# A change to a kernel

A Trainium2 kernel in raw Bass. Each change is traced through the code before it is run; then its result is given, and at the end why.

## The inputs

From the reference program:

~~~python
D_MODEL = 1024
BATCH = 1
SEQ = 256
DEPTH = 1
CTX_LEN = 256
GRID_W = 64
A_HEADS = 4
A_DK = 128
A_DV = 128
A_KW = A_HEADS * A_DK
A_VW = A_HEADS * A_DV
A_CHUNK = 64
B_GROUPS = 4
B_GW = 128
B_W = B_GROUPS * B_GW
B_CHUNK = 2 * GRID_W
D_FF = -(-8 * D_MODEL // (3 * 256)) * 256
N_MOD = 6
EPS = 1e-6
CTX_STATE_COLS = 2 * A_KW + A_VW
SPLIT_IDX = (A_KW, 2 * A_KW, 2 * A_KW + A_VW, 3 * A_KW + A_VW, 3 * A_KW + 2 * A_VW,
             3 * A_KW + 2 * A_VW + B_W, 3 * A_KW + 2 * A_VW + 2 * B_W,
             3 * A_KW + 2 * A_VW + 2 * B_W + D_MODEL)
IN_COLS = 3 * A_KW + 2 * A_VW + 2 * B_W + 2 * D_MODEL
DEPTH_2 = 2
GLA_HEADS = 4
GLA_DK = 128
GLA_DV = 256
GLA_GATE_RANK = 16
GLA_GATE_TAU = 16.0
GLA_CHUNK = 64
GLA_PROJ = GLA_HEADS * (2 * GLA_DK + 2 * GLA_DV) + GLA_GATE_RANK
SWA_HEADS = 16
SWA_KV_HEADS = 4
SWA_GROUP = SWA_HEADS // SWA_KV_HEADS
SWA_HEAD_DIM = 64
SWA_WINDOW = 128
SWA_BLOCK = 128
ROT_DIM = SWA_HEAD_DIM // 4
ROPE_THETA = 500000.0
def setup_inputs(seed=0):
    out = dict(first_inputs(seed))
    for name, value in second_inputs(seed + 1).items():
        if name != "x":
            out[name + "_2"] = value
    return out
def setup_inputs(seed=0):
    import zlib
    import numpy as np
    out = dict(_drawn_inputs(seed))
    spreads = {}
    factors = {'ctx': 6.684,
     'c_ctx': 8.0,
     'b_mod': 3.808,
     'g_norm_a': 3.344,
     'ln_v_g': 5.54,
     'ln_v_b': 8.0,
     'b_s': 3.652,
     'norm_g_2': 3.778,
     'gla_b_g2_2': 4.394,
     'gla_norm_g_2': 7.933,
     'kv_mod_b_2': 6.692,
     'kv_norm_g_2': 8.0,
     'swa_sinks_2': 64.0,
     'final_norm_g_2': 8.841}
    for name, (base, spread) in spreads.items():
        noise = np.random.default_rng([zlib.crc32(name.encode()), seed]).standard_normal(out[name].shape)
        drawn = base * np.exp(spread * noise) if base else spread * noise
        out[name] = __import__('jax').numpy.asarray(drawn.astype(out[name].dtype))
    for name, factor in factors.items():
        out[name] = (out[name] * factor).astype(out[name].dtype)
    return out
~~~

## The kernel

This version passes the check below. Parts that the changes do not touch are left out, as marked.

~~~python
from contextlib import ExitStack
import numpy as np
from concourse import bass, mybir
D, T, P, KT = 1024, 256, 128, 8
FF = 2816
FT = FF // P
HEADS, CHUNK, NCH = 4, 64, 4
RING = 4
SLOT = 2048
EXPERTS, PH, TOPK = 16384, 8, 16
EPS = 1e-6
PAIRS = EXPERTS // (2 * P)
# ... lines 13 to 30 left out
        self.sems = sems
# ... lines 32 to 35 left out
    def skip(self, name, n):
        self.seen[name] = self.seen.get(name, 0) + n
    def more(self, name, n=1):
        self.skip(name, n)
        return self.value(name, self.seen[name])
    def refill(self, name):
        self.fills[name] = self.fills.get(name, 0) + 1
        return self.fills[name] > 1
    def freed(self, name):
        return self.value(name, self.fills[name] - 1)
    def stepped(self):
        self.steps += 1
        return self.value("dve_step", self.steps)
# ... lines 49 to 68 left out
def build(nc, a, out):
    f32, u32, i32 = mybir.dt.float32, mybir.dt.uint32, mybir.dt.int32
    ALU, ACT, AX = mybir.AluOpType, mybir.ActivationFunctionType, mybir.AxisListType
    MUL, ADD, SUB = ALU.mult, ALU.add, ALU.subtract
    ctx = ExitStack()
    with ctx:
        def sb(name, shape, dt=f32):
            return ctx.enter_context(nc.sbuf_tensor(name, shape, dt))
        ctx_at = -(-nc.sbuf_base // 32) * 32
        ctxT = sb("ctxT", [P, KT, T])
        h_at = nc.sbuf_base
        H = sb("H", [P, KT, 2 * T])
        ring_at = nc.sbuf_base
        ring = sb("ring", [P, RING, SLOT])
        xT = sb("xT", [P, KT, T])
# ... lines 84 to 97 left out
        lbs = sb("lbs", [P, 2, 8])
        nrm_at = nc.sbuf_base
        nrm = sb("nrm", [P, 2, T])
# ... lines 101 to 106 stand in the diff
            return vec[:, VEC[name][0]:VEC[name][1]]
        def C(name):
# ... lines 109 to 118 left out
        def kt(ap, k=KT):
            return ap.rearrange("p (k t) -> p k t", k=k)
        mod_pair = H[:, :, :].rearrange("p k t -> p (k t)").rearrange("p (s c) -> p s c", s=2)
        hT = H[:, :, :].rearrange("p k t -> p (k t)")[:, 0:KT * T].rearrange("p (k t) -> p k t", k=KT)
        hT2 = H[:, :, :].rearrange("p k t -> p (k t)")[:, KT * T:2 * KT * T].rearrange("p (k t) -> p k t", k=KT)
        Hc, Hx = H[:, :, 0:T], H[:, :, T:2 * T]
        ident, ones, iota = C("ident"), C("ones"), C("iota")
        BK = [ctx.enter_context(nc.psum_tensor(f"bank{i}", [P, 512], f32)) for i in range(8)]
        NAMES = (["consts_in", "x_in", "ctx_in", "mix_in", "sub_in", "wgl_in", "pos_in", "wg2_in", "cact", "act_step", "dve_step",
                  "mod_acc", "mod_quad", "mod_used", "mod_v", "mod_turn", "mod_bank", "proj", "turn", "bank4", "bank5", "sq", "ms", "var", "std", "h",
                  "q_hi", "q_lo", "hi", "split", "lb", "gate", "gates_f", "logf", "expo", "exps", "lin_in",
                  "scores", "masked", "dstate", "state", "o_sum", "o_bank0", "o_bank1", "osq", "oms", "ovar", "ostd", "odiag", "orep",
                  "o_done", "wctx", "s0", "s0_in", "vln", "sgu", "merged", "rows", "y_out", "out_done", "trig",
# ... lines 132 to 138 stand in the diff
        M1 = cut([("fg0", 2048), ("fg1", 2048), ("cum0", 2048), ("cum1", 2048),
# ... lines 140 to 148 left out
        xin_hi = nc.alloc_sbuf_tensor_at("xin_hi", [P, 2, SLOT], f32r, offset=arena_at + 4 * 4096)
# ... lines 150 to 158 left out
        M4 = cut([("kS", 1024), ("vS", 512), ("vP", 2048), ("cosT", 256), ("sinT", 256), ("qS", 2048), ("tR", 512),
# ... lines 160 to 166 left out
        yN = arena[:, 0:2048].rearrange("p (a d) -> p a d", a=2)
# ... lines 168 to 174 left out
        hP = M5["hP"].rearrange("p (k t) -> p k t", k=KT)
# ... lines 176 to 187 left out
        def peer_sections(l):
            queries = [(a["peer_wq"][l], PH, "q_lo", 1)]
# ... lines 190 to 196 stand in the diff
                    + [(a["w_in"], 9, "proj", 2), (a["w_mod"], 2, "mod_acc", 1), (a["w_in"], 5, "proj", 2)]
# ... lines 198 to 211 left out
        for dram, panels, signal, _ in SECTIONS:
# ... lines 213 to 221 left out
        for _, panels, signal, _ in SECTIONS:
# ... lines 223 to 227 left out
        for _, panels, signal, per in SECTIONS:
# ... lines 229 to 259 left out
        def _(sync):
# ... lines 261 to 268 stand in the diff
            def load(src):
                nonlocal n
                if n >= RING:
# ... lines 272 to 277 stand in the diff
                    sync.dma_start(mix_in, a["mix"]).then_inc(sems["mix_in"], 16)
            for dram, panels, signal, per in SECTIONS:
# ... lines 280 to 314 left out
                sync.wait_ge(sems["proj"], total["proj"] + BLOCKS)
# ... lines 316 to 338 left out
        def _(pe):
# ... lines 340 to 342 left out
            def next_panel():
                n = panel[0]
                pe.wait_ge(sems[f"loaded{n % RING}"], e.more(f"loaded{n % RING}", 16))
                panel[0] += 1
                return slot(n)
# ... lines 348 to 353 left out
            def mod_first(panels):
                pe.wait_ge(sems["cact"], e.more("cact"))
                if e.refill("mod_bank"):
                    pe.wait_ge(sems["mod_bank"], e.freed("mod_bank"))
                done = []
                def turned():
                    n = done[-1]
                    pe.wait_ge(sems["mod_row"], len(done))
                    for c in range(2 * n, 2 * n + 2):
                        mm(BK[6][:, 2 * c:2 * c + 2], mod_rows[0:2, c * P:(c + 1) * P], ident[0:2, 0:2], start=True, stop=True)
                def own_turned(x):
                    pe.wait_ge(sems["mod_v"], x + 1)
                    for j in range(2):
                        for s in range(2):
                            c = 2 * (2 * OWN[x] + j) + s
                            last = mm(BK[6][:, c:c + 1], own_sums[:, x, s, j * P:(j + 1) * P], ones[:, 0:1], start=True, stop=True)
                    return last
                for n in range(panels):
                    if n in OWN:
                        e.skip(f"loaded{panel[0] % RING}", 16)
                        panel[0] += 1
                        continue
                    w = next_panel().rearrange("p (k c) -> p k c", k=KT)
                    q = len(done)
                    for k in range(KT):
                        last = mm(BK[q % 4][0:2, 0:2 * P], cact[:, k:k + KT + 1:KT], w[:, k, :], start=(k == 0), stop=(k == KT - 1))
                    last.then_inc(sems["mod_acc"], 1)
                    if q:
                        turned()
# ... lines 383 to 388 stand in the diff
            def mod_between(n):
                for _ in range(n):
                    e.skip(f"loaded{panel[0] % RING}", 16)
                    panel[0] += 1
            def mod_fold(panels):
                if e.refill("mod_bank"):
                    pe.wait_ge(sems["mod_bank"], e.freed("mod_bank"))
                pe.wait_ge(sems["mod_quad"], e.more("mod_quad", panels))
# ... lines 397 to 400 left out
            def turn_over(times):
                name = f"bank{4 + e.tile % 2}"
                if e.fills.get(name):
# ... lines 404 to 417 stand in the diff
                for n in range(panels):
                    w = next_panel().rearrange("p (k c) -> p k c", k=ks)
                    for j in range(tiles):
                        bank = ring_bank()
                        for k in range(ks):
                            if first and n == 0 and j == 0:
                                fresh(k, int(first), name)
                            last = mm(bank[:, 0:width], w[:, k, j * P:(j + 1) * P], rhs(k), start=(k == 0), stop=(k == ks - 1))
                        last.then_inc(sems["proj"], 1)
# ... lines 427 to 433 left out
                        last.then_inc(sems["proj"], 1)
# ... lines 435 to 466 left out
            def lin_out(m, h, dirs, E, vcols, s0):
# ... lines 468 to 482 left out
                for x in range(E):
                    for d in range(dirs):
                        qd = kt(m[f"qd{d}"] if dirs == 2 else m["qi0"], 4)
                        for r in range(NCH):
# ... lines 487 to 493 left out
                            last = mm(o[:, x * T + c * CHUNK:x * T + (c + 1) * CHUNK], st[:, x * P:(x + 1) * P],
                                      qd[:, h, c * CHUNK:(c + 1) * CHUNK], start=False, stop=(r == NCH - 1),
                                      skip_group_check=True)
# ... lines 497 to 513 left out
            def lin_spread(diag):
                pe.wait_ge(sems["odiag"], e.more("odiag"))
                for n in range(8):
# ... lines 517 to 526 stand in the diff
                pe.wait_ge(sems["sub_in"], e.more("sub_in", 16))
                qT = M5["qT"].rearrange("p (s t) -> p s t", s=16)
                sel = M5["sel"].rearrange("p (b r n) -> p b r n", b=2, r=3)
                def rank_bank(n):
                    if e.refill(f"rank_bank{n % 4}"):
                        pe.wait_ge(sems[f"rank_bank{n % 4}"], e.freed(f"rank_bank{n % 4}"))
# ... lines 533 to 558 left out
                    last.then_inc(sems["proj"], 1)
# ... lines 560 to 580 left out
                            last.then_inc(sems["proj"], 1)
# ... lines 582 to 625 left out
                    last.then_inc(sems["rows" if j else "w_free0"], 1)
# ... lines 627 to 638 left out
                    value_rows(j % 2, False, j == 3)
                for r in range(2):
# ... lines 641 to 648 stand in the diff
                proj_cols(1, lambda k: H[:, k, :], 2 * T, first=(2 if n == 0 else 0))
                mod_between(2)
            for _ in range(2):
# ... lines 652 to 667 left out
                        last.then_inc(sems["proj"], 1)
# ... lines 669 to 671 left out
                        pe.wait_ge(sems["xin_hi"], 2 * (p - XF) + 2)
                        if p == XF:
                            pe.wait_ge(sems["x_hi"], 2)
                            pe.wait_ge(sems["x_lo"], 2)
# ... lines 676 to 682 left out
                            pe.wait_ge(sems["xin_lo"], p - XF + 1)
# ... lines 684 to 686 left out
                    last.then_inc(sems["proj"], 1)
# ... lines 688 to 773 left out
                        last.then_inc(sems["proj"], 1)
                pe.wait_ge(sems["up_hi"], 2 * p + 2)
                if p == 0:
                    pe.wait_ge(sems["up_lo"], 1)
# ... lines 778 to 787 left out
                            pe.wait_ge(sems["up_lo"], p + 1)
# ... lines 789 to 795 left out
            def down(n, j, d, a_, b_):
                w = wd_split[:, n % 2, a_, :].rearrange("p (j d) -> p j d", j=2)
                return mm(BK[d // 2][:, d % 2 * T:(d % 2 + 1) * T], w[:, j, d * P:(d + 1) * P], hf_split[:, b_, 2 * n + j, :],
                          start=(n == j == a_ == b_ == 0 and d % 2 == 0), stop=(n == FT // 2 - 1 and j == 1 and a_ == 1),
                          skip_group_check=True)
            for n in range(FT // 2 - 1):
                next_panel()
                pe.wait_ge(sems["hf_lo"], n + 1)
                for j in range(2):
                    pe.wait_ge(sems["wd_hi"], 2 * n + j + 1)
                    for a_, b_ in ((0, 0), (0, 1), (1, 0)):
                        if a_ == 1:
                            pe.wait_ge(sems["wd_lo"], 2 * n + j + 1)
                        for d in range(KT):
                            last = down(n, j, d, a_, b_)
                last.then_inc(sems["rows"], 1)
# ... lines 812 to 814 left out
            pe.wait_ge(sems["hf_lo"], FT // 2)
            pe.wait_ge(sems["wd_hi"], FT)
            pe.wait_ge(sems["wd_lo"], FT)
            for d in range(KT):
                for j in range(2):
                    for a_, b_ in ((0, 0), (0, 1), (1, 0)):
                        last = down(FT // 2 - 1, j, d, a_, b_)
                if d % 2:
                    last.then_inc(sems["down"] if d < 7 else sems["rows"], 1)
# ... lines 824 to 831 stand in the diff
            turn_over(4)
# ... lines 833 to 860 left out
                    last.then_inc(sems["proj"], 1)
# ... lines 862 to 882 left out
            og_tiles(4)
# ... lines 884 to 890 stand in the diff
            def kq_tile(m, h):
                if m % 2 == 0:
                    kq_panel[0] = next_panel().rearrange("p (k c) -> p k c", k=KT)
# ... lines 894 to 898 left out
                last.then_inc(sems["proj"], 1)
            def rot(n, back):
                pe.wait_ge(*e.tile_out(back))
                src = kS[:, n, :] if n < 4 else qS[:, n - 4, :]
# ... lines 903 to 914 left out
                last.then_inc(sems["proj"], 1)
# ... lines 916 to 920 left out
            def att_scores(h):
# ... lines 922 to 927 left out
                    pe.wait_ge(sems["att_sfree"], e.more("att_sfree"))
                mm(b[:, 0:P], q[:, 0:P], kS[r, g, 0:P], start=True, stop=True)
                mm(b[:, P:3 * P], q[:, P:2 * P], kS[r, g, 0:2 * P], start=True, stop=True).then_inc(sems["att_s"], 1)
            def att_out(h):
# ... lines 932 to 934 left out
                if s == 0:
                    if e.refill(f"att_bank{j % 2}"):
                        pe.wait_ge(sems[f"att_bank{j % 2}"], e.freed(f"att_bank{j % 2}"))
                mm(b[:, 0:P], vP[:, 0, g, s, :], pT[:, h % 2, 0:P], start=(s == 0), stop=False, skip_group_check=True)
# ... lines 939 to 944 stand in the diff
                    q_at.append(e.tile)
# ... lines 946 to 950 left out
                    att_scores(2 * (j - 2) + 1)
# ... lines 952 to 975 stand in the diff
                for tt in range(2):
# ... lines 977 to 981 left out
        def _(act):
            e = Counts(sems)
            A = act.activation
            def evac(name, dst, func, width=T, split=None, **kw):
# ... lines 986 to 988 left out
                src = BK[b][:, 0:width]
# ... lines 990 to 1004 stand in the diff
                if shift is not None:
                    for k in range(KT):
                        act.wait_ge(sems["hs"], e.more("hs"))
# ... lines 1008 to 1017 stand in the diff
            def lin_copy(m, h, E):
                oT, osq = kt(m["oT"], 4 * E), kt(m["osq"] if E == 2 else m["tA"], 4 * E)
                act.wait_ge(sems["o_sum"], e.more("o_sum"))
                src = BK[2 + h % 2][:, 0:E * T].rearrange("p (x t) -> p x t", x=E)
                A(oT[:, h * E:(h + 1) * E, :], src, ACT.Copy)
                A(osq[:, h * E:(h + 1) * E, :], src, ACT.Square).then_inc(sems[f"o_bank{h % 2}"], 1)
            def lin_root(stats):
                act.wait_ge(sems["ovar"], e.more("ovar"))
                A(stats, stats, ACT.Sqrt).then_inc(sems["ostd"], 1)
            def peer(l, scale_col, shift):
                def hi_q(h):
                    m = QUERY[l][h]
                    act.wait_ge(sems[f"loaded{m % RING}"], 16 * (m // RING + 1 + (PAIRS * l if m % RING < 2 else 0)))
                    for j in range(2):
                        half = slice(j * D, (j + 1) * D)
                        A(q_split[:, h % 2, 0, half], slot(m)[:, half], ACT.Copy).then_inc(sems["q_hi"], 1)
                if l == 0:
# ... lines 1035 to 1041 stand in the diff
                    A(h_split[:, 0, k, :], hP[:, k, :], ACT.Identity, bias=modc[:, shift + k:shift + k + 1]).then_inc(sems["h"], 1)
                qT = M5["qT"].rearrange("p (s t) -> p s t", s=16)
# ... lines 1044 to 1099 left out
                        act.wait_ge(sems["proj"], done + b - 1)
# ... lines 1101 to 1131 left out
                    act.wait_ge(sems["rows" if b % 2 else "w_free0"], (FT // 2 if b % 2 else 0) + PAIRS * l + 1)
# ... lines 1133 to 1137 left out
                        act.wait_ge(sems["rows" if b % 2 else "w_free0"],
                                    i * 2 + ((FT // 2 if b % 2 else 0) + PAIRS * l + b // 2))
# ... lines 1140 to 1145 left out
            A(lbs[:, 0, :], lbs[:, 0, :], ACT.Sigmoid).then_inc(sems["gate"], 1)
            for src, dst, there in ((ctxT, Hc, "ctx_in"), (xT, Hx, "x_in")):
# ... lines 1148 to 1156 stand in the diff
                    A(dst[:, k, :], dst[:, k, :], ACT.Identity, bias=modc[:, shift + k:shift + k + 1]).then_inc(sems["h"], 1)
            def forgets(d, hs):
                for h in hs:
# ... lines 1160 to 1163 left out
            def ctx_weights(d):
                act.wait_ge(sems["cums"], e.more("cums"))
# ... lines 1166 to 1168 left out
                last.then_inc(sems["wexp"], 1)
# ... lines 1170 to 1223 left out
                    A(xin_hi[:, p % 2, part], slot(m)[:, part], ACT.Copy).then_inc(sems["xin_hi"], 1)
# ... lines 1225 to 1228 left out
                    act.wait_ge(sems["x_free"], 1)
                    for j in range(2):
                        part = slice(4 * j, 4 * j + 4)
                        A(x_split[:, 0, part, :], Hx[:, part, :], ACT.Copy).then_inc(sems["x_hi"], 1)
# ... lines 1233 to 1256 left out
            act.wait_ge(sems["vvar"], e.more("vvar"))
# ... lines 1258 to 1268 left out
            e.tiles("proj", 16)
# ... lines 1270 to 1274 left out
                    A(wd_split[:, p % 2, 0, half], slot(m)[:, half], ACT.Copy).then_inc(sems["up_hi"], 1)
# ... lines 1276 to 1281 left out
                act.wait_ge(sems["hs"], e.more("hs"))
# ... lines 1283 to 1286 left out
                A(hf_split[:, 0, 2 * n:2 * n + 2, :], hf[:, 2 * n:2 * n + 2, :], ACT.Copy).then_inc(sems["hf_hi"], 1)
# ... lines 1288 to 1292 left out
                    A(wd_split[:, n % 2, 0, half], slot(m)[:, half], ACT.Copy).then_inc(sems["wd_hi"], 1)
# ... lines 1294 to 1303 left out
                e.tiles("proj", 2)
                act.wait_ge(sems["proj"], e.seen["proj"])
# ... lines 1306 to 1313 left out
            for n in range(2, FT // 2):
                act.wait_ge(sems["rows"], n - 1)
                hi_down(n)
            e.skip("rows", FT // 2)
            for k in range(KT):
# ... lines 1319 to 1324 stand in the diff
            for k in range(KT):
                act.wait_ge(sems["hs"], e.more("hs"))
                A(hT[:, k, :], hT[:, k, :], ACT.Identity, bias=modc[:, k:k + 1]).then_inc(sems["h"], 1)
# ... lines 1328 to 1330 left out
            A(M3["glT"][0:16, :], BK[evac_gl][0:16, 0:T], ACT.Copy).then_inc(sems[f"bank{evac_gl}"], 1)
# ... lines 1332 to 1348 left out
            A(M3["dec"][:, 0:16].rearrange("p (h c) -> p h c", h=4), chunks(M3["cum0"])[:, :, :, CHUNK - 1], ACT.Exp,
              scale=tau).then_inc(sems["exps"], 1)
# ... lines 1351 to 1377 left out
                    act.wait_ge(sems["hs"], e.more("hs"))
# ... lines 1379 to 1408 left out
                    A(kt(M4["oS"], 8)[:, j, :], BK[2 + j % 2][:, 0:T], ACT.Copy).then_inc(sems[f"att_bank{j % 2}"], 1)
# ... lines 1410 to 1426 left out
            rows = out.rearrange("o (a p) d -> p (o a) d", p=P)
# ... lines 1428 to 1436 left out
        def _(dve):
            e = Counts(sems)
            TT, TS, STT = dve.tensor_tensor, dve.tensor_scalar, dve.scalar_tensor_tensor
            def ring_tile(name):
                b = 4 + e.tile % 2
                e.tile += 1
                dve.wait_ge(sems[name], e.more(name))
# ... lines 1444 to 1450 stand in the diff
                    dve.wait_ge(sems["mod_acc"], q + 1)
                    dve.tensor_copy(mod_rows[0:2, n * 2 * P:(n + 1) * 2 * P], BK[q % 4][0:2, 0:2 * P]).then_inc(sems["mod_row"], 1)
                    copied.append(n)
                def own(x, s):
                    r = panel[0] % RING
                    if s == 0:
                        dve.wait_ge(sems[f"loaded{r}"], e.more(f"loaded{r}", 16))
                    w, acc = ring[:, r, :].rearrange("p (k c) -> p k c", k=KT), own_sums[:, x, s, :]
                    for k in range(KT):
                        col = cact[:, s * KT + k:s * KT + k + 1]
                        if k == 0:
                            ins = TS(acc, w[:, 0, :], col, None, MUL)
                        else:
                            dve.wait_ge(sems["dve_step"], e.stepped())
                            ins = STT(acc, w[:, k, :], col, acc, MUL, ADD)
                        if k < KT - 1:
                            ins.then_inc(sems["dve_step"], 1)
                    if s:
# ... lines 1469 to 1481 stand in the diff
                TT(modc[:, 0:2 * panels], both[:, :, 0], bias, ADD)
                TT(modc[:, 48:48 + 2 * panels], both[:, :, 1], bias, ADD).then_inc(sems["mod_bank"], 1)
                dve.wait_ge(sems["mod_bank"], mod_uses[0] + 1)
                mod_uses[0] += 1
            slots = []
            def mod_between(n, c_col, first=0, last=KT):
                if first == 0:
                    slots.clear()
                    for _ in range(n):
                        r = panel[0] % RING
                        panel[0] += 1
                        dve.wait_ge(sems[f"loaded{r}"], e.more(f"loaded{r}", 16))
                        slots.append(r)
                wrapped = n == 2 and slots[1] < slots[0]
                part = ring[:, 0:RING:RING - 1, :] if wrapped else ring[:, slots[0]:slots[0] + n, :]
                w = part.rearrange("p s (k c) -> p s k c", k=KT)
                acc, turned = macc[:, 0:n, :], (nrm[:, 0:2, :] if n == 2 else macc[:, 1:2, :])
                for k in range(first, last):
                    col = cact[:, c_col + k:c_col + k + 1]
                    ins = TS(acc, w[:, :, 0, :], col, None, MUL) if k == 0 else STT(acc, w[:, :, k, :], col, acc, MUL, ADD)
                    if k < KT - 1:
                        ins.then_inc(sems["dve_step"], 1)
                        dve.wait_ge(sems["dve_step"], e.stepped())
                if last < KT:
                    return
                ins.then_inc(sems["mod_acc"], n)
                mods_done[0] += n
                dve.wait_ge(sems["mod_acc"], mods_done[0])
                dve.transpose(turned.rearrange("p s c -> p (s c)"), acc.rearrange("p s c -> p (s c)")).then_inc(sems["dve_step"], 1)
                dve.wait_ge(sems["dve_step"], e.stepped())
                to = quad[:, summed[0]:summed[0] + n, :, :].rearrange("p n j w -> p n (j w)")
                dve.tensor_reduce(to[:, ::-1, :] if wrapped else to, turned.rearrange("p s (b q) -> p s b q", q=32),
                                  AX.X, ADD).then_inc(sems["mod_quad"], n)
                summed[0] += n
# ... lines 1516 to 1527 left out
            def used(n):
                for _ in range(n):
                    e.skip(f"loaded{panel[0] % RING}", 16)
                    panel[0] += 1
            def make_gain(i, scale, g):
# ... lines 1533 to 1540 stand in the diff
                for k in range(KT):
                    ins = STT(dst[:, k, :], src[:, k, :], g[:, k:k + 1], nrm[:, 0, :], MUL, MUL)
                    if shift:
# ... lines 1544 to 1552 stand in the diff
                dve.wait_ge(*e.tile_out())
            lins = [0, 0]
            def lin(m, dirs, E, root_buf, dv, s0, last_steps, behind=None):
                sc = m["sc"].rearrange("p (b q n) -> p b q n", b=2, q=4)
                oT = kt(m["oT"], 4 * E)
                for h in range(HEADS):
# ... lines 1559 to 1561 left out
                    for d in range(dirs):
                        for hf in range(2):
                            rows, cols = slice(64 * hf, 64 * hf + 64), slice(64 * hf, 64 * hf + 64)
                            src = BK[h % 2][:, :].rearrange("p (q n) -> p q n", q=4)
# ... lines 1566 to 1580 left out
                                ins.then_inc(sems["dve_step"], 1)
                                dve.wait_ge(sems["dve_step"], e.stepped())
# ... lines 1583 to 1590 left out
                    dve.wait_ge(sems["xin_hi"], 2 * (p - XF) + j + 1)
                    ins = TT(ring_lo[:, XIN[p] % RING, part], slot(XIN[p])[:, part], xin_hi[:, p % 2, part].bitcast(f32), SUB)
                ins.then_inc(sems["xin_lo"], 1)
            def roots(stats, diag, dv):
                dve.wait_ge(sems["oms"], e.more("oms"))
                TS(stats, BK[0][:, 0:8], 1.0 / dv, EPS, MUL, ADD).then_inc(sems["ovar"], 1)
                dve.wait_ge(sems["ostd"], e.more("ostd"))
                dve.reciprocal(stats, stats).then_inc(sems["dve_step"], 1)
                dve.wait_ge(sems["dve_step"], e.stepped())
                TT(diag.rearrange("p (n q) -> p n q", n=8), ident.unsqueeze(1).broadcast_to([P, 8, P]),
                   stats.unsqueeze(2).broadcast_to([P, 8, P]), MUL).then_inc(sems["odiag"], 1)
# ... lines 1602 to 1608 left out
                ins.then_inc(sems["dve_step"], 1)
                dve.wait_ge(sems["dve_step"], e.stepped())
# ... lines 1611 to 1626 left out
                dve.reciprocal(root_buf, root_buf).then_inc(sems["dve_step"], 1)
                dve.wait_ge(sems["dve_step"], e.stepped())
                for b in range(8):
                    if b >= 4:
                        dve.wait_ge(sems["dve_step"], gate_block(b))
                    TT(oT[:, b, :], oT[:, b, :], root_buf[:, b // 2 * T:(b // 2 + 1) * T], MUL).then_inc(sems["o_done"], 1)
            iota16 = iota[:, 0:16].unsqueeze(1).broadcast_to([P, P, 16])
            def peer(l):
# ... lines 1635 to 1639 left out
                        ).then_inc(sems["h_lo"], 1)
# ... lines 1641 to 1652 left out
                    ins.then_inc(sems["dve_step"], 1)
                    dve.wait_ge(sems["dve_step"], e.stepped())
# ... lines 1655 to 1661 left out
                    ins.then_inc(sems["dve_step"], 1)
                    dve.wait_ge(sems["dve_step"], e.stepped())
                    for _, rest, values, indices in rows:
                        ins = dve.max_index(indices[:, 8:16], values[:, 8:16], rest)
                    ins.then_inc(sems["dve_step"], 1)
# ... lines 1667 to 1683 left out
                        dve.wait_ge(sems["dve_step"], e.steps)
# ... lines 1685 to 1690 left out
                        ins.then_inc(sems["dve_step"], 1)
                        dve.wait_ge(sems["dve_step"], e.stepped())
                        first8(rows).then_inc(sems["dve_step"], 1)
                        dve.wait_ge(sems["dve_step"], e.stepped())
                    elif name == "place":
                        dve.wait_ge(sems["dve_step"], e.steps)
                        TT(M5["sm"][:, 0:8], cv[:, :, 0], cv[:, :, 0], ALU.max).then_inc(sems["dve_step"], 1)
                        dve.wait_ge(sems["dve_step"], e.stepped())
# ... lines 1699 to 1822 left out
                    e.end_loop(V_PAIRS[l])
# ... lines 1824 to 1829 stand in the diff
                else:
# ... lines 1831 to 1836 stand in the diff
            e.step()
            g = V("lb_gamma").rearrange("p (l n) -> p l n", l=2)
            TT(lbs[:, 0, :], g[:, 0, :], g[:, 1, :], SUB).then_inc(sems["lb"], 1)
            dve.wait_ge(sems["gate"], e.more("gate"))
# ... lines 1841 to 1855 stand in the diff
            dve.wait_ge(sems["x_in"], e.more("x_in", 16))
            for k in range(KT):
                STT(Hc[:, k, :], ctxT[:, k, :], gain[:, 1, k:k + 1], macc[:, 0, :], MUL, MUL).then_inc(sems["hs"], 1)
                ins = STT(Hx[:, k, :], xT[:, k, :], gain[:, 0, k:k + 1], nrm[:, 0, :], MUL, MUL)
                ins.then_inc(sems["hs"], 1)
            dve.wait_ge(sems["hs"], 2 * KT)
# ... lines 1862 to 1867 left out
            def scans(d):
# ... lines 1869 to 1874 left out
                ins.then_inc(sems["cums"], 1)
                TS(fg[d], fg[d], -1.0, 1.0, MUL, ADD).then_inc(sems["dve_step"], 1)
                dve.wait_ge(sems["cums"], d + 1)
                dve.wait_ge(sems["dve_step"], e.stepped())
            def exponents(d):
# ... lines 1880 to 1882 left out
                    dve.wait_ge(sems["exps"], e.more("exps"))
# ... lines 1884 to 1904 stand in the diff
            mod_between(2, 0)
            for d in range(2):
                dve.wait_ge(sems["wexp"], e.more("wexp"))
                TT(kt(W_[d], 4), kt(W_[d], 4), fg[d][:, :, 0:T], MUL).then_inc(sems["wctx"], 1)
# ... lines 1909 to 2213 left out
            for j in range(11):
# ... lines 2215 to 2222 left out
                        att_div(h)
# ... lines 2224 to 2230 stand in the diff
            norm(xT, xT, V("final_norm_g"), False)
        @block.gpsimd
        def _(pool):
            e = Counts(sems)
            pool.dma_start(subT, a["subT"][0]).then_inc(sems["sub_in"], 16)
            pool.wait_ge(sems["modulated"], 1)
# ... lines 2237 to 2335 left out
~~~

## The check

Each version is built for the chip and then run in the instruction-level simulator with its race detector on. The run must end, and the outputs must be finite and agree with the reference within bounds. A version can fail by a data race, a semaphore race, a deadlock, NaN or inf, wrong values, a read of memory that it has not written, or a refusal by the build. The simulator fills memory that was never written with NaN and refuses most reads of bytes that still belong to an earlier tile.

## Change 1, to the kernel above

~~~diff
--- before.py
+++ after.py
@@ -101,6 +101,7 @@
         macc = sb("macc", [P, 3, T])
         quad = sb("quad", [P, 30, 2, 4])
         fold = sb("fold", [P, 224])
+        eps = sb("eps", [P, 8])
         arena_at = nc.sbuf_base
         arena = sb("arena", [P, 32768])
         def V(name):
@@ -132,7 +133,7 @@
                   "roped", "rope_in", "att_s", "att_max", "att_exp", "att_p", "att_o", "att_bank0", "att_bank1",
                   "peer_sm", "peer_ex", "routes", "ranked", "rank_bank0", "rank_bank1", "rank_bank2", "rank_bank3",
                   "p2", "p2_act", "square", "g_mm", "g_gate", "g_store", "negated", "mixed", "w_hi", "w_ready", "w_free0", "vpad",
-                  "mod_row", "mod_cols", "att_sfree", "hs", "vvar", "vstd", "modulated", "wexp", "cums", "zln", "up_hi", "up_lo", "h_lo", "hf_hi", "hf_lo", "wd_hi", "wd_lo", "down", "x_new", "xstd", "xin_hi", "xin_lo", "x_free", "x_hi", "x_lo", "mod_in0", "mod_in1", "mod_in2", "mod_in3"]
+                  "mod_row", "mod_cols", "att_sfree", "hs", "vvar", "vstd", "modulated", "wexp", "cums", "zln", "up_hi", "up_lo", "h_lo", "hf_hi", "hf_lo", "wd_hi", "wd_lo", "down", "x_new", "xstd", "xin_hi", "xin_lo", "x_free", "x_hi", "x_lo", "eps", "early", "mod_in0", "mod_in1", "mod_in2", "mod_in3"]
                  + [f"loaded{i}" for i in range(RING)])
         sems = {n: ctx.enter_context(nc.semaphore(n)) for n in NAMES}
         block = ctx.enter_context(nc.Block())
@@ -190,7 +191,7 @@
             return queries + [((a["peer_u"][l], a["peer_v"][l]), 2 * PAIRS, None, 0)]
         V_PAIRS = (14, 2)
         DOWN_MODS = 5
-        OWN = (2, 5)
+        OWN = (0, 3)
         SECTIONS = ([(a["w_mod"], 1, "mod_v" if n in OWN else "mod_acc", 1) for n in range(8)]
                     + [(a["w_in"], 1, "proj", 2), (a["w_mod"], 2, "mod_acc", 1)] * 4
                     + [(a["w_in"], 1, "proj", 4), (a["w_mod"], 2, "mod_acc", 1)] * 2
@@ -261,8 +262,6 @@
             e = Counts(sems)
             sync.dma_start(vec[:, :], a["vec"]).then_inc(sems["consts_in"], 16)
             sync.dma_start(con[:, :], a["con"]).then_inc(sems["consts_in"], 16)
-            sync.dma_start(ctxT[:, :, :], a["ctxT"]).then_inc(sems["ctx_in"], 16)
-            sync.dma_start(xT[:, :, :], a["xT"]).then_inc(sems["x_in"], 16)
             n, freed, layer = 0, [], 0
             total = {"proj": 0, "mod_acc": 0, "mod_v": 0, "rows": 0, "up_lo": 0, "q_lo": 0}
             at = {id(a["mod_w1"]): 16}
@@ -272,6 +271,9 @@
                     sync.wait_ge(sems[freed[n - RING][0]], freed[n - RING][1])
                 sync.dma_start(slot(n), src).then_inc(sems[f"loaded{n % RING}"], 16)
                 n += 1
+                if n == 2:
+                    sync.dma_start(ctxT[:, :, :], a["ctxT"]).then_inc(sems["ctx_in"], 16)
+                    sync.dma_start(xT[:, :, :], a["xT"]).then_inc(sems["x_in"], 16)
                 if n == 8:
                     sync.dma_start(masks[:, :, :, :], a["masks"]).then_inc(sems["mix_in"], 16)
                     sync.dma_start(wsT, a["wsT"]).then_inc(sems["mix_in"], 16)
@@ -383,6 +385,9 @@
                     if q + 1 >= 4:
                         pe.wait_ge(sems["mod_row"], q - 2)
                     done.append(n)
+                    if q == 0:
+                        norm(Hc)
+                        norm(Hx)
                 own_turned(0)
                 turned()
                 own_turned(1).then_inc(sems["mod_cols"], 1)
@@ -404,14 +409,15 @@
                     pe.wait_ge(sems[name], e.value(name, e.fills[name]))
                 for _ in range(times):
                     mm(BK[4 + e.tile % 2][:, :], ones, con[:, 0:512], start=True, stop=True)
-            def norm(src):
-                for k in range(KT):
+            def norm(src, blocks=range(KT)):
+                for k in blocks:
                     pe.wait_ge(sems["sq"], e.more("sq"))
                     if k == 0:
-                        if e.refill("var"):
-                            pe.wait_ge(sems["var"], e.freed("var"))
+                        if e.refill("std"):
+                            pe.wait_ge(sems["std"], e.freed("std"))
                     last = mm(BK[7][:, 0:T], ones, src[:, k, :], start=(k == 0), stop=(k == KT - 1))
-                last.then_inc(sems["ms"], 1)
+                if k == KT - 1:
+                    last.then_inc(sems["ms"], 1)
             def fresh(k, blocks=1, name="h"):
                 pe.wait_ge(sems[name], e.more(name, blocks))
             def proj_cols(panels, rhs, width, ks=KT, tiles=2, cols=P, first=False, name="h"):
@@ -517,10 +523,14 @@
                     last = mm(BK[n // 4][:, n % 4 * P:(n % 4 + 1) * P], ones, diag[:, n * P:(n + 1) * P], start=True, stop=True)
                 last.then_inc(sems["orep"], 1)
             def rows_out():
-                turn_over(2)
-                pe.wait_ge(sems["y_out"], e.more("y_out"))
+                turn_over(1)
                 for k in range(KT):
+                    if k % 4 == 0:
+                        pe.wait_ge(sems["y_out"], e.more("y_out", 2))
                     turn([yN[:, tt, k * P:(k + 1) * P] for tt in range(2)])
+                    if k >= 2:
+                        norm(hT, [k - 2])
+                norm(hT, [KT - 2, KT - 1])
             def peer(l):
                 norm(hP)
                 turn_over(4)
@@ -641,8 +651,6 @@
                     e.skip(f"loaded{r}", 16 * PAIRS)
                 rows_out()
             pe.wait_ge(sems["consts_in"], e.more("consts_in", 32))
-            norm(Hc)
-            norm(Hx)
             mod_first(8)
             turn_over(2)
             for n in range(4):
@@ -824,8 +832,8 @@
             for k in range(KT):
                 pe.wait_ge(sems["sq"], e.more("sq"))
                 if k == 0:
-                    e.refill("var")
-                    pe.wait_ge(sems["var"], e.freed("var"))
+                    e.refill("std")
+                    pe.wait_ge(sems["std"], e.freed("std"))
                 mm(BK[7][:, 0:T], ones, hT[:, k, :], start=(k == 0), stop=(k == KT - 1), skip_group_check=True)
                 last = mm(BK[7][:, T:2 * T], ones, hT2[:, k, :], start=False, stop=(k == KT - 1), skip_group_check=True)
             last.then_inc(sems["ms"], 1)
@@ -884,7 +892,6 @@
             o8 = kt(M3["oT"], 8)
             proj_cols(4, lambda k: o8[:, k, :], T, first=True, name="o_done")
             peer(0)
-            norm(hT)
             turn_over(4)
             kS, qS = kt(M4["kS"], 4), kt(M4["qS"], 8)
             kq_panel = [None]
@@ -939,6 +946,17 @@
                 mm(b[:, P:2 * P], vP[:, 0, g, s, :], pT[:, h % 2, P:2 * P], start=False, stop=False, skip_group_check=True)
                 last = mm(b[:, P:2 * P], vP[:, 1, g, s, :], pT[:, h % 2, 2 * P:3 * P], start=False, stop=(s == 1), skip_group_check=True)
                 last.then_inc(sems["att_o"], 1)
+            oS = kt(M4["oS"], 8)
+            w_out = []
+            def out_early(t, blocks):
+                if not w_out:
+                    w_out.append(next_panel().rearrange("p (k c) -> p k c", k=KT))
+                for k in blocks:
+                    pe.wait_ge(sems[f"att_bank{k % 2}"], k // 2 + 1)
+                    last = mm(BK[6 + t][:, 0:T], w_out[0][:, k, t * P:(t + 1) * P], oS[:, k, :], start=(k == 0), stop=(k == KT - 1),
+                              skip_group_check=True)
+                if blocks[-1] == KT - 1:
+                    last.then_inc(sems["proj"], 1)
             q_at, turned_at = [], []
             for j in range(11):
                 if j < 8:
@@ -952,24 +970,35 @@
                 if j >= 3:
                     for h in (2 * (j - 3), 2 * (j - 3) + 1):
                         pe.wait_ge(sems["att_p"], e.more("att_p"))
+                        if h == 12:
+                            out_early(0, [0, 1, 2, 3])
+                        if h == 14:
+                            out_early(0, [4])
+                            out_early(1, [0, 1, 2, 3])
+                        if h == 15:
+                            out_early(0, [5])
+                            out_early(1, [4, 5])
                         turned_at.append(e.tile)
                         turn([pS[:, h % 2, n * P:(n + 1) * P] for n in range(3)])
                         if h == 1:
                             pe.wait_ge(sems["vpad"], e.more("vpad"))
                         if h:
                             att_out(h - 1)
+            for t in range(2):
+                out_early(t, [6])
             att_out(15)
-            pe.wait_ge(sems["att_bank0"], e.more("att_bank0", 4))
-            pe.wait_ge(sems["att_bank1"], e.more("att_bank1", 4))
-            oS = kt(M4["oS"], 8)
+            for t in range(2):
+                out_early(t, [7])
             for n in range(4):
-                proj_cols(1, lambda k: oS[:, k, :], T)
+                if n:
+                    proj_cols(1, lambda k: oS[:, k, :], T)
                 if n == 0:
                     mod_between(2)
                 if n == 2:
+                    pe.wait_ge(sems["early"], 2)
+                if n == 2:
                     mod_fold(4)
             peer(1)
-            norm(hT)
             turn_over(5)
             for x in range(2):
                 pe.wait_ge(sems["h"], e.more("h", KT // 2))
@@ -990,15 +1019,18 @@
                 if split:
                     src = src.rearrange("p (t n) -> p t n", t=split)
                 A(dst, src, func, **kw).then_inc(sems[f"bank{b}"], 1)
-            def squares(src, dst, name):
+            def squares(src, dst, name, early=0):
                 for k in range(KT):
-                    if name:
+                    if k < early:
+                        e.skip(name, 1)
+                        act.wait_ge(sems["early"], k + 1)
+                    elif name:
                         e.tiles(name, 1)
                         act.wait_ge(*e.tile_out())
                     A(dst[:, k, :], src[:, k, :], ACT.Square).then_inc(sems["sq"], 1)
             def std_root():
-                act.wait_ge(sems["var"], e.more("var"))
-                A(nrm[:, 1, :], nrm[:, 0, :], ACT.Sqrt).then_inc(sems["std"], 1)
+                act.wait_ge(sems["ms"], e.more("ms"))
+                A(nrm[:, 1, :], BK[7][:, 0:T], ACT.Sqrt, scale=1.0 / D, bias=eps[:, 0:1]).then_inc(sems["std"], 1)
             def norm(src, dst, shift, name=None):
                 squares(src, dst, name)
                 std_root()
@@ -1008,10 +1040,8 @@
                         A(dst[:, k, :], dst[:, k, :], ACT.Identity, bias=modc[:, shift + k:shift + k + 1]).then_inc(sems["h"], 1)
             def rows_out(n, y):
                 act.wait_ge(sems["rows"], e.more("rows", n))
-                for tt in range(2):
-                    for x in range(2):
-                        last = A(y[:, tt, x * 512:(x + 1) * 512], BK[2 * tt + x][:, :], ACT.Copy)
-                last.then_inc(sems["y_out"], 1)
+                for x in range(2):
+                    A(y[:, 0, x * 512:(x + 1) * 512], BK[x][:, :], ACT.Copy).then_inc(sems["y_out"], 1)
             def lin_turned(m, h, dirs):
                 for d in range(dirs):
                     evac("turn", kview(m, h, d, dirs), ACT.Copy, split=2)
@@ -1035,7 +1065,7 @@
                     act.wait_ge(sems["o_done"], 1 + 8)
                 hi_q(0)
                 hi_q(1)
-                squares(xT, hP, "proj")
+                squares(xT, hP, "proj", early=2 * l)
                 std_root()
                 for k in range(KT):
                     act.wait_ge(sems["hs"], e.more("hs"))
@@ -1148,9 +1178,10 @@
                 act.wait_ge(sems[there], e.more(there, 16))
                 for k in range(KT):
                     A(dst[:, k, :], src[:, k, :], ACT.Square).then_inc(sems["sq"], 1)
+            act.wait_ge(sems["eps"], 1)
             for root in (macc[:, 0, :], nrm[:, 0, :]):
-                act.wait_ge(sems["var"], e.more("var"))
-                A(root, root, ACT.Sqrt).then_inc(sems["std"], 1)
+                act.wait_ge(sems["ms"], e.more("ms"))
+                A(root, BK[7][:, 0:T], ACT.Sqrt, scale=1.0 / D, bias=eps[:, 0:1]).then_inc(sems["std"], 1)
             for k in range(KT):
                 for dst, shift in ((Hc, 48), (Hx, 0)):
                     act.wait_ge(sems["hs"], e.more("hs"))
@@ -1319,6 +1350,7 @@
                 act.wait_ge(sems["x_new"], k + 1)
                 A(hT[:, k, :], xT[:, k, :], ACT.Square)
                 A(hT2[:, k, :], xT[:, k, :], ACT.Square, scale=V("g_final")[:, k:k + 1]).then_inc(sems["sq"], 1)
+            e.skip("ms", 1)
             act.wait_ge(sems["var"], e.more("var"))
             A(nrm[:, 1, :], nrm[:, 1, :], ACT.Sqrt, scale=1.0 / D).then_inc(sems["std"], 1)
             A(nrm[:, 0, :], nrm[:, 0, :], ACT.Sqrt).then_inc(sems["xstd"], 1)
@@ -1444,7 +1476,7 @@
                 return BK[b], sems[f"bank{b}"]
             panel = [0]
             mods, summed = [0], [0]
-            def mod_first(panels, bias):
+            def mod_first(panels, bias, roots):
                 copied = []
                 def row(n):
                     q = len(copied)
@@ -1469,13 +1501,17 @@
                         panel[0] += 1
                         ins.then_inc(sems["mod_v"], 1)
                 rows = [n for n in range(panels) if n not in OWN]
-                for x in range(2):
-                    used(OWN[x] - panel[0])
-                    for s in range(2):
-                        row(rows[2 * x + s])
-                        own(x, s)
+                used(OWN[0] - panel[0])
+                own(0, 0)
+                own(0, 1)
+                row(rows[0])
+                roots()
+                used(OWN[1] - panel[0])
+                own(1, 0)
+                row(rows[1])
+                own(1, 1)
                 used(panels - panel[0])
-                for n in rows[4:]:
+                for n in rows[2:]:
                     row(n)
                 dve.wait_ge(sems["mod_cols"], 1)
                 both = BK[6][:, 0:4 * panels].rearrange("p (n s) -> p n s", s=2)
@@ -1533,8 +1569,7 @@
                 STT(gain[:, i, :], modc[:, scale:scale + 8], 1.0, g, ADD, MUL).then_inc(sems["dve_step"], 1)
                 dve.wait_ge(sems["dve_step"], e.stepped())
             def norm(src, dst, g, shift):
-                dve.wait_ge(sems["ms"], e.more("ms"))
-                TS(nrm[:, 0, :], BK[7][:, 0:T], 1.0 / D, EPS, MUL, ADD).then_inc(sems["var"], 1)
+                e.skip("ms", 1)
                 dve.wait_ge(sems["std"], e.more("std"))
                 dve.reciprocal(nrm[:, 0, :], nrm[:, 1, :]).then_inc(sems["dve_step"], 1)
                 dve.wait_ge(sems["dve_step"], e.stepped())
@@ -1544,9 +1579,13 @@
                         ins.then_inc(sems["hs"], 1)
                     elif k % 4 == 3:
                         ins.then_inc(sems["h"], 4)
-            def residual(name, gate, also={}):
+            def residual(name, gate, also={}, early=0):
                 for k in range(KT):
-                    bank, free = ring_tile(name)
+                    if k < early:
+                        dve.wait_ge(sems[name], e.more(name))
+                        bank, free = BK[6 + k], sems["early"]
+                    else:
+                        bank, free = ring_tile(name)
                     STT(xT[:, k, :], bank[:, 0:T], modc[:, gate + k:gate + k + 1], xT[:, k, :], MUL, ADD).then_inc(free, 1)
                     if k in also:
                         also[k]()
@@ -1824,6 +1863,9 @@
                 value_blocks(1 + 2 * V_PAIRS[l], PAIRS // 2 - 1 - 2 * V_PAIRS[l])
                 e.skip("loaded0", 16 * PAIRS)
                 e.skip("loaded1", 16 * PAIRS)
+                dve.wait_ge(sems["rows"], FT // 2 + PAIRS * (l + 1))
+                for x in range(2):
+                    dve.tensor_copy(yN[:, 1, x * 512:(x + 1) * 512], BK[2 + x][:, :]).then_inc(sems["y_out"], 1)
                 bias = V("mod_b_2")
                 if l == 0:
                     mod_out((modc[:, 40:48], 0, bias[:, 40:48]), (kvm[:, 0:16], 8, V("kv_mod_b")), (modc[:, 0:32], 24, bias[:, 48:80]))
@@ -1831,6 +1873,7 @@
                     mod_out((modc[:, 40:48], 0, bias[:, 88:96]))
                 residual("turn", 40)
             dve.wait_ge(sems["consts_in"], e.more("consts_in", 32))
+            dve.memset(eps[:, :], EPS).then_inc(sems["eps"], 1)
             dve.memset(fold[:, :], 0.0).then_inc(sems["dve_step"], 1)
             dve.wait_ge(sems["dve_step"], e.stepped())
             dve.tensor_reduce(fold[:, 96:128], ident.rearrange("p (b c) -> p c b", b=4), AX.X, ADD).then_inc(sems["dve_step"], 1)
@@ -1841,15 +1884,14 @@
             TS(lbs[:, 1, :], lbs[:, 0, :], -1.0, 1.0, MUL, ADD).then_inc(sems["dve_step"], 1)
             dve.wait_ge(sems["dve_step"], e.stepped())
             dve.wait_ge(sems["cact"], e.more("cact"))
-            for root in (macc[:, 0, :], nrm[:, 0, :]):
-                dve.wait_ge(sems["ms"], e.more("ms"))
-                TS(root, BK[7][:, 0:T], 1.0 / D, EPS, MUL, ADD).then_inc(sems["var"], 1)
-            for root in (macc[:, 0, :], nrm[:, 0, :]):
-                dve.wait_ge(sems["std"], e.more("std"))
-                ins = dve.reciprocal(root, root)
-            ins.then_inc(sems["dve_step"], 1)
-            dve.wait_ge(sems["dve_step"], e.stepped())
-            mod_first(8, V("b_mod")[:, 0:16])
+            def first_roots():
+                e.skip("ms", 2)
+                for root in (macc[:, 0, :], nrm[:, 0, :]):
+                    dve.wait_ge(sems["std"], e.more("std"))
+                    ins = dve.reciprocal(root, root)
+                ins.then_inc(sems["dve_step"], 1)
+                dve.wait_ge(sems["dve_step"], e.stepped())
+            mod_first(8, V("b_mod")[:, 0:16], first_roots)
             make_gain(1, 56, V("g_mix"))
             make_gain(0, 8, V("g_mix"))
             dve.wait_ge(sems["ctx_in"], e.more("ctx_in", 16))
@@ -1884,21 +1926,19 @@
                 for h in range(4):
                     STT(chunks(M1["tA"])[:, h], last[:, h], -0.5, x4[:, h], MUL, ADD)
                 TT(chunks(M1["tB"]), last, x4, SUB).then_inc(sems["expo"], 1)
-            used(1)
-            mod_between(2, 0)
-            used(1)
+            for _ in range(2):
+                used(1)
+                mod_between(2, 0)
             e.tiles("proj", 4)
             gates(0)
-            mod_between(2, 0)
             dve.wait_ge(sems["mix_in"], e.more("mix_in", 48))
             scans(0)
             exponents(0)
-            used(1)
-            mod_between(2, 0)
-            used(1)
+            for _ in range(2):
+                used(1)
+                mod_between(2, 0)
             e.tiles("proj", 4)
             gates(1)
-            mod_between(2, 0)
             scans(1)
             exponents(1)
             used(1)
@@ -2224,7 +2264,7 @@
                 if j >= 3:
                     e.tiles("turn", 2)
             used(6)
-            residual("proj", 16, {k: lambda k=k: mod_between(2, 16, k * 4, k * 4 + 4) for k in range(2)})
+            residual("proj", 16, {k: lambda k=k: mod_between(2, 16, k * 4, k * 4 + 4) for k in range(2)}, early=2)
             used(3)
             mod_out((modc[:, 32:40], 0, V("mod_b_2")[:, 80:88]))
             peer(1)
~~~

### Trace

1. Hunks in order.
- New SBUF `eps` [P,8]; `arena_at` moves up 32 bytes. New semaphores `eps`, `early`.
- `OWN` (2,5)→(0,3): owners of ring slots 0 and 3. ctxT/xT DMAs move after two panel loads.
- PE: the two first norms move inside `mod_first`; `norm` takes blocks and waits on `std` rather than `var` for BK[7].
- PE `rows_out`: one `turn_over`, `y_out` waited in two lots of 2, norm interleaved. Down norm uses `std`. The separate `norm(hT)` calls go.
- PE `out_early`: BK[6], BK[7], `att_bank0/1`, `early`.
- ACT: `squares(early)`, Sqrt straight from BK[7], `rows_out` copies only `y[:,0]`; skip of `ms` before the down roots.
- DVE: `mod_first` reordered, roots moved, `norm` without the TS, `residual(early)`, copies of BK[2], BK[3] to `yN[:,1]`, eps memset, `mod_between` moved ahead of `gates`.

2. Space and eps. 32 bytes per partition is small; the full total cannot be formed. The bias `eps[:, 0:1]` is a [P,1] SBUF pointer, and BK[7] as fp32 input is legal for ScalarE. `dve.memset(eps...).then_inc(sems["eps"], 1)` meets `act.wait_ge(sems["eps"], 1)` before the first Sqrt. Closed.

3. First phase: does moving the norms hang? Loads 0 and 1 need no free slot, then ctxT and xT are issued. PE skips panel 0, multiplies panel 1 into BK[0] (`mod_acc` 1), then runs `norm(Hc)`. ACT squares do not depend on panels. Its Sqrt waits `ms` 1 and raises `std` to 1; `norm(Hx)` is fill 2 and waits `std`>=1. DVE does own(0,0), own(0,1) on slot 0, row(1), then the roots with `std` 1 and 2. None of these waits on a later PE step.

4. `mod_first` counts. Rows are [1,2,4,5,6,7]. DVE panel goes 0→1, `used(2)` makes it 3, own(1) uses slot 3 and makes it 4, `used(4)` makes it 8. Six rows are copied: rows[0], rows[1], then four. On PE, q=3 waits `mod_row`>=1 before q=4 reuses BK[0], whose reader was row 0. Load 4 waits `mod_v` 1, load 7 waits `mod_v` 2. `own_turned` selects columns by `OWN[x]`. Counts agree. The placement of `mod_rows` and `own_sums` is left out, so overlap with Hc cannot be tested.

5. BK[7] and `std`. Fills 1 and 2 are the first norms. `norm(hT)` in the left-out lines is fill 3; the down norm is fill 4 and waits `std`>=3, raised after ACT has read BK[7]. Fill 5 in `peer(0)` waits `std`>=4. ACT raises that one after `var`, whose DVE increment lies in omitted lines. DVE skips `ms` by 3 in all, so its down wait asks 4; ACT has consumed 3 and skips 1. The counts stay aligned on the printed lines.

6. Reordered `mod_between`. SECTIONS holds one w_in panel then two w_mod panels, four times; `used(1)` and `mod_between(2)` twice match that. `gates(0)` now follows four tiles and two pairs. Panel counting holds.

7. `out_early`. Block k waits `att_bank{k%2}` >= k//2+1. At h=12 blocks 0..3 need heads up to 7, and `att_out(11)` is next, so they are issued. Block 4 at h=14 needs heads 8, 9; block 5 at h=15 needs 10, 11; block 6 after the loop needs 12, 13; block 7 follows `att_out(15)`. For each t, k runs 0..7 in order with start at 0. `proj` rises for t=0 then t=1. DVE `residual(early=2)` waits one `proj` each and reads BK[6], BK[7] without advancing its tile. ACT skips `proj` by one and waits `early` k+1, also without advancing. PE waits `early` 2 before `mod_fold(4)` and before the next norm on BK[7]. Whether omitted attention lines use BK[6] or BK[7] is not visible. The printed handshake closes.

8. DVE `rows` wait: `FT // 2 + PAIRS * (l + 1)`. Down gives ten increments plus the one at d=7, 11 = FT//2. Each layer adds PAIRS = 64 by the odd half, in step with ACT's own wait form. Thus 75 at l=0, 139 at l=1; BK[2], BK[3] are complete when copied.

9. `y_out`. Before, ACT made all four copies and one increment followed them. Now ACT makes two increments:
`A(y[:, 0, x * 512:(x + 1) * 512], BK[x][:, :], ACT.Copy).then_inc(sems["y_out"], 1)`
and DVE makes two for `yN[:, 1, ...]`. PE does, at k=0, `e.more("y_out", 2)`, so it waits `y_out`>=2, then turns `yN[:, tt, 0:128]` for tt=0 and 1. It needs ACT x=0 and DVE x=0. Can two be reached otherwise? ACT and DVE each wait `rows` independently, and no wait lies between them. ACT x=0 plus ACT x=1 makes 2 with neither DVE copy done. DVE x=0 plus DVE x=1 also makes 2 with no ACT copy done.

10. Does something else order PE's first turns after DVE x=0? `turn_over(1)` concerns banks 4/5 and was passed before this wait. The `norm(hT, [k - 2])` waits begin only at k=2, after the turns for k=0 and k=1. The residual that feeds them does follow the DVE copies, but too late. The k=4 wait asks 4, all increments, and is sound. So the wait at k=0 is met by differing sets of increments on one semaphore from two unordered engines. It occurs at l=0 (value 2) and again at l=1 (value 6).

11. `rows_out` for deadlock: PE turns k=0 and 1, k=2 needs a bank freed by the residual, which DVE reaches after its copies and `mod_out`; `mod_fold` for it precedes `rows_out` on PE. Squares k-2 need only turn k-2. No cycle.

12. Weighing. Steps 3 to 8 leave no printed fault. Step 9 is structural on every schedule: the ambiguous threshold of 2 exists whatever the timing, though in a likely timing each engine contributes one increment and the values come out right. The consequent unordered read of `yN[:,1]` by PE is the same fault seen through memory, and comes after the wait. Expected first failure: a semaphore race on `y_out`, with a data race on `yN` as the nearest alternative.

Verdict before the run: it fails with a semaphore race (chance of passing: 12 in 100).

### Result

The version failed with a semaphore race.

~~~text
SemaphoreRace: PE (I-9215) waits for semaphore $158 y_out >= 2, which can be met by DVE (I-20902) (incremented it to 1), DVE (I-20903) (incremented it to 2) and also by Activation (I-16388) (incremented it to 3), Activation (I-16389) (incremented it to 4): on hardware the wait may pass after either.
~~~

## Trying a fix

Step 9 of the trace found this fault. PE's I-9215 is the `y_out` >= 2 wait at k=0; DVE's I-20902 and I-20903 could meet it alone, as could Activation's I-16388 and I-16389. Each engine needs its own semaphore, waited once per half; merely asking 4 at k=0 would lose the split.

~~~diff
--- before.py
+++ after.py
@@ -135,5 +135,5 @@
                   "p2", "p2_act", "square", "g_mm", "g_gate", "g_store", "negated", "mixed", "w_hi", "w_ready", "w_free0", "vpad",
                   "mod_row", "mod_cols", "att_sfree", "hs", "vvar", "vstd", "modulated", "wexp", "cums", "zln", "up_hi", "up_lo", "h_lo", "hf_hi", "hf_lo", "wd_hi", "wd_lo", "down", "x_new", "xstd", "xin_hi", "xin_lo", "x_free", "x_hi", "x_lo", "eps", "early", "mod_in0", "mod_in1", "mod_in2", "mod_in3"]
-                 + [f"loaded{i}" for i in range(RING)])
+                 + [f"loaded{i}" for i in range(RING)] + ["y_dve"])
         sems = {n: ctx.enter_context(nc.semaphore(n)) for n in NAMES}
         block = ctx.enter_context(nc.Block())
@@ -527,5 +527,6 @@
                 for k in range(KT):
                     if k % 4 == 0:
-                        pe.wait_ge(sems["y_out"], e.more("y_out", 2))
+                        pe.wait_ge(sems["y_out"], e.more("y_out"))
+                        pe.wait_ge(sems["y_dve"], e.more("y_dve"))
                     turn([yN[:, tt, k * P:(k + 1) * P] for tt in range(2)])
                     if k >= 2:
@@ -1866,5 +1867,5 @@
                 dve.wait_ge(sems["rows"], FT // 2 + PAIRS * (l + 1))
                 for x in range(2):
-                    dve.tensor_copy(yN[:, 1, x * 512:(x + 1) * 512], BK[2 + x][:, :]).then_inc(sems["y_out"], 1)
+                    dve.tensor_copy(yN[:, 1, x * 512:(x + 1) * 512], BK[2 + x][:, :]).then_inc(sems["y_dve"], 1)
                 bias = V("mod_b_2")
                 if l == 0:
~~~

PE now waits 1 and 2 on each semaphore at l=0, then 3 and 4 at l=1. Each has one incrementing engine, whose copies follow program order, so both row tiles of the half are ready. One more semaphore should fit. A left-out wait on `y_out`, or an arena reader unordered with the DVE copies into `yN[:, 1]`, could still fail behind the first fault, but the printed lines show neither. Chance of passing: 80 in 100.

The patched version passed the check.

The pass confirms that a semaphore per engine closes the fault, in the simulator only, as the patched version was not run on a chip. It is a cure: each half of `yN` is named by one count from each engine. It gives up no overlap of the change and costs one semaphore. The two semaphores that the change itself adds, `eps` and `early`, do not share the slip: their printed increments all come from DVE. The clear pass also settles the left-out waits and readers doubted in the forecast.

## Why change 1 failed

The message gives the rule: a wait must not be one that different sets of increments can meet. Before the change ACT made all four copies into `yN` and a single increment followed the last, so one count named them all. Software has to supply that order on a chip too: the Trainium skill's architecture page calls unsynchronised access to one memory by independent engines a real hazard, and the turning matmul could read old bytes.

The trace in hindsight. Step 9 decided it, and step 10's 6 at l=1 recounts correctly. Step 12 guessed that "in a likely timing each engine contributes one increment"; in the run that was checked, DVE made both of the first two. The other numbers recount: 11 = FT // 2, 75 and 139 for `rows`, and six copied rows. The patched version keeps the `out_early`, `OWN`, `eps` and `std` lines, so the points closed in steps 3 to 8 are borne out in the simulator. Steps 4, 5 and 7 leaned on left-out lines for the place of `mod_rows`, the `var` increment and attention's use of BK[6] and BK[7]. The data race on `yN` shares the cause and is gone with it.

To carry over. When work counted by one engine is split over two engines, check every partial threshold on the shared semaphore: if different sets of increments can reach it and nothing orders the uncounted increments after the wait or after the counted ones, the wait does not name the data it guards. Where nothing orders the two engines, as here, the wait for the full total (4, and 8 at l=1) is the only one on the shared semaphore that a single set of increments meets; 3 would still be met by different sets.
